# A change to a kernel

A Trainium2 kernel in Tile. Each change is traced through the code before it is run; then its result is given, and at the end why.

## The inputs

From the reference program:

~~~python
D_MODEL = 1024
BATCH = 1
SEQ = 1024
DEPTH = 1
MIX_WIDTH = D_MODEL
POOL_WIDTH = MIX_WIDTH // 2
POOL_WINDOWS = (2, 4, 8, 16)
N_POOL_GROUPS = len(POOL_WINDOWS)
POOL_GROUP_DIM = POOL_WIDTH // N_POOL_GROUPS
RET_WIDTH = MIX_WIDTH - POOL_WIDTH
RET_HEADS = 4
RET_HEAD_DIM = RET_WIDTH // RET_HEADS
RET_CHUNK = 128
ROPE_BASE = 10000.0
IN_WIDTH = POOL_WIDTH + 4 * RET_WIDTH
D_FF = 2816
EPS = 1e-6
kernel_name = "macaron_pool_retention_hybrid"
_drawn_inputs = setup_inputs
def setup_inputs(seed: int = 0) -> dict:
    key = jax.random.key(seed)
    ks = jax.random.split(key, 20)
    f32 = jnp.float32
    def nrm(k, shape, fan_in):
        return jax.random.normal(k, shape, f32) * (fan_in ** -0.5)
    def gain(k, shape):
        return 1.0 + 0.05 * jax.random.normal(k, shape, f32)
    L = DEPTH
    return {
        "x": jax.random.normal(ks[0], (BATCH, SEQ, D_MODEL), f32),
        "ffn1_norm": gain(ks[1], (L, D_MODEL)),
        "ffn1_w1": nrm(ks[2], (L, D_MODEL, D_FF), D_MODEL),
        "ffn1_w3": nrm(ks[3], (L, D_MODEL, D_FF), D_MODEL),
        "ffn1_w2": nrm(ks[4], (L, D_FF, D_MODEL), D_FF),
        "mix_norm": gain(ks[5], (L, D_MODEL)),
        "w_in": nrm(ks[6], (L, D_MODEL, IN_WIDTH), D_MODEL),
        "pool_w": nrm(ks[7], (L, N_POOL_GROUPS, POOL_GROUP_DIM, POOL_GROUP_DIM), POOL_GROUP_DIM),
        "pool_scale": gain(ks[8], (L, POOL_WIDTH)),
        "ret_norm": gain(ks[9], (L, RET_WIDTH)),
        "w_out": nrm(ks[10], (L, MIX_WIDTH, D_MODEL), MIX_WIDTH),
        "ffn2_norm": gain(ks[11], (L, D_MODEL)),
        "ffn2_w1": nrm(ks[12], (L, D_MODEL, D_FF), D_MODEL),
        "ffn2_w3": nrm(ks[13], (L, D_MODEL, D_FF), D_MODEL),
        "ffn2_w2": nrm(ks[14], (L, D_FF, D_MODEL), D_FF),
        "final_norm": gain(ks[15], (D_MODEL,)),
    }
def setup_inputs(seed=0):
    import zlib
    import numpy as np
    out = dict(_drawn_inputs(seed))
    spreads = {}
    factors = {'ret_norm': 3.411, 'ffn2_norm': 3.474}
    for name, (base, spread) in spreads.items():
        noise = np.random.default_rng([zlib.crc32(name.encode()), seed]).standard_normal(out[name].shape)
        drawn = base * np.exp(spread * noise) if base else spread * noise
        out[name] = __import__('jax').numpy.asarray(drawn.astype(out[name].dtype))
    for name, factor in factors.items():
        out[name] = (out[name] * factor).astype(out[name].dtype)
    return out
~~~

## The kernel

This version passes the check below.

~~~python
from collections import deque
from contextlib import ExitStack
from itertools import chain
import concourse.bass as bass
import concourse.tile as tile
from concourse import mybir
from concourse._compat import with_exitstack
F32 = mybir.dt.float32
F32R = mybir.dt.float32r
AF = mybir.ActivationFunctionType
ALU = mybir.AluOpType
PSUM = bass.MemoryType.PSUM
DRAM = bass.MemoryType.DRAM
P = 128
T = 1024
D = 1024
FF = 2816
NK = D // P
NF = FF // P
NP = NF // 2
HT = 512
EPS = 1e-6
HEADS = 4
WINDOWS = (2, 4, 8, 16)
U = 512
PAD = 16
SPARE = 32
LEAD = 4
AHEAD = 3
N_PLAIN = 3
STEPS = (
    ("11", "11", 0, True),
    ("12", "21", 1, True),
    ("s2", "t2", 0, False),
    ("s1", "t1", 2, True),
    ("s3", "t3", 0, False),
    ("s4", "22", 2, False),
    ("22", "t4", 0, False),
)
TS = {"t2": 0, "t1": 1, "t4": 2, "t3": 3}
GS = {"t3": 0, "t1": 1, "t4": 2, "t2": 3}
BLOCKS = {"11": 0, "12": 1, "21": 2, "22": 3}
@with_exitstack
def block(ctx, tc, a):
    nc = tc.nc
    const = ctx.enter_context(tc.tile_pool(name="const", bufs=1))
    edge = ctx.enter_context(tc.tile_pool(name="edge", bufs=1, side="right"))
    nc.vector.memset(edge.tile([P, 248], F32, name="edge")[:, :1], 0.0)
    rp = ctx.enter_context(tc.tile_pool(name="rp", bufs=1))
    wp = ctx.enter_context(tc.tile_pool(name="wp", bufs=3))
    tp = ctx.enter_context(tc.tile_pool(name="tp", bufs=1))
    pp = ctx.enter_context(tc.tile_pool(name="pp", bufs=8, space=PSUM))
    dp = ctx.enter_context(tc.tile_pool(name="dp", bufs=1, space=DRAM))
    ones = const.tile([P, P], F32R, name="ones")
    raw = wp.tile([P, U], F32, name="raw", tag="raw")
    nc.vector.memset(raw[:, :P], 1.0)
    nc.scalar.copy(ones, raw[:, :P])
    cols = const.tile([P, 40], F32, name="cols")
    g_ffn1, g_mix, g_ffn2, g_fin = (cols[:, 8 * i:8 * i + 8] for i in range(4))
    g_ret, s_pool = cols[:, 32:36], cols[:, 36:40]
    invc = const.tile([P, 16], F32, name="invc")
    rcol = const.tile([P, NK], F32, name="rcol")
    nc.vector.memset(const.tile([P, SPARE], F32, name="spare")[:, :1], 0.0)
    def ps(n=HT):
        t = pp.tile([P, HT], F32, name="ps", tag="ps")
        return t[:, :n]
    def split(src, hi, lo):
        nc.scalar.copy(hi, src)
        nc.vector.tensor_tensor(out=lo, in0=src, in1=hi.bitcast(F32), op=ALU.subtract)
    def sub(out, x, y):
        nc.vector.tensor_tensor(out=out, in0=x, in1=y, op=ALU.subtract)
    early = {}
    def fetch(*key, into=None):
        if key not in early:
            raw = wp.tile([P, U], F32, name="raw", tag="raw")
            nc.sync.dma_start(out=raw, in_=a[key[0]][key[1:]])
            early[key] = into or tuple(wp.tile([P, U], F32R, name="w" + p, tag="w" + p) for p in "hl")
            split(raw, *early[key])
    def unit(*key, then=None):
        fetch(*key)
        if then:
            fetch(*then)
        return early.pop(key)
    def mm3(out, l, r, start, stop, chained=False):
        (lh, ll), (rh, rl) = l, r
        nc.tensor.matmul(out, lh, rh, start=start, stop=False, skip_group_check=chained)
        nc.tensor.matmul(out, ll, rh, start=False, stop=False, skip_group_check=chained)
        nc.tensor.matmul(out, lh, rl, start=False, stop=stop, skip_group_check=chained)
    def cut(pair, *idx):
        return tuple(x[idx] for x in pair)
    def blk(pair, i):
        return cut(pair, slice(None), slice(i * P, i * P + P))
    def halves(n=2):
        return [slice(i * T // n, (i + 1) * T // n) for i in range(n)]
    HV = halves()
    temps = [None]
    def short(tag, w, dt=F32):
        return temps[0](tag, dt)[:, :w]
    def rstd(r, n):
        w = r.shape[-1]
        hi, lo = short("n0", w, F32R), short("n1", w, F32R)
        split(r, hi, lo)
        yield
        o = ps(w)
        nc.tensor.matmul(o, ones, hi, start=True, stop=False)
        nc.tensor.matmul(o, ones, lo, start=False, stop=True)
        yield from root(o, r, n)
    def root(o, r, n):
        w = r.shape[-1]
        v = short("n2", w)
        nc.vector.tensor_scalar(out=v, in0=o, scalar1=1.0 / n, scalar2=EPS, op0=ALU.mult, op1=ALU.add)
        yield
        nc.scalar.activation(r, v, AF.Abs_reciprocal_sqrt)
        yield
        s = short("rs", w)
        nc.vector.tensor_tensor(out=s, in0=r, in1=r, op=ALU.mult)
        nc.vector.tensor_tensor(out=s, in0=s, in1=v, op=ALU.mult)
        nc.vector.tensor_scalar(out=s, in0=s, scalar1=-0.5, scalar2=1.5, op0=ALU.mult, op1=ALU.add)
        nc.vector.tensor_tensor(out=r, in0=r, in1=s, op=ALU.mult)
    class Norm:
        def __init__(self, sq):
            self.r = rp.tile([P, T], F32, name="r", tag="r")
            self.sq, self.n = sq, 0
        def add(self, x, sl, first, eng=None):
            w = sl.stop - sl.start
            if first:
                nc.scalar.activation(self.r[:, sl], x, AF.Square)
                return
            self.n += 1
            sq = self.sq(self.n)[:, :w]
            nc.scalar.activation(sq, x, AF.Square)
            (eng or nc.vector).tensor_tensor(out=self.r[:, sl], in0=self.r[:, sl], in1=sq, op=ALU.add)
        def finish(self, sl):
            for _ in rstd(self.r[:, sl], D):
                pass
        def last(self, x, sl, n):
            first = not hasattr(self, "o")
            if first:
                self.o = ps(sl.stop - sl.start)
                nc.tensor.matmul(self.o, ones.bitcast(F32), self.r[:, sl], start=True, stop=False)
            self.n += 1
            sq = self.sq(self.n)[:, :sl.stop - sl.start]
            nc.scalar.activation(sq, x, AF.Square)
            if not first:
                nc.tensor.matmul(self.o, ones.bitcast(F32), self.prev, start=False, stop=False)
            self.prev = sq
            if n == 0:
                nc.tensor.matmul(self.o, ones.bitcast(F32), sq, start=False, stop=True)
                for _ in root(self.o, self.r[:, sl], D):
                    pass
    def scale_split(x, gain, hi, lo):
        nc.scalar.activation(hi, x, AF.Copy, scale=gain)
        nc.vector.scalar_tensor_tensor(
            out=lo, in0=x, scalar=gain, in1=hi.bitcast(F32), op0=ALU.mult, op1=ALU.subtract
        )
    class Weights:
        def __init__(self, sets, into):
            self.into, self.pools = into, None
            self.units, self.tiles = [], []
            for n, (src, names) in enumerate(sets):
                at = len(self.units)
                if names is SEVEN:
                    src, i = src
                    for b, need in (("21", 0), ("11", 0), ("12", 1), ("22", 0)):
                        self.tiles.append(((n, b), at + need, a[src][i, BLOCKS[b]]))
                    self.units += [(n, name, False) for name in SEVEN]
                else:
                    for k, (i, b) in enumerate(names):
                        self.tiles.append(((n, i, b), at + k, a[src][i, BLOCKS[b]]))
                        self.units.append((n, (i, b), n == len(sets) - 1))
            self.last_at = at
            self.raw, self.ready, self.at, self.loaded = {}, {}, 0, 0
            self.n_raw = self.n_slot = 0
        def load(self, upto):
            while self.loaded < len(self.tiles) and self.tiles[self.loaded][1] <= upto:
                key, _, part = self.tiles[self.loaded]
                pool = wp if self.pools is None or self.n_raw % 5 < 3 else self.pools
                self.n_raw += self.pools is not None
                t = self.raw[key] = pool.tile([P, U], F32, name="raw", tag="raw")
                nc.sync.dma_start(out=t, in_=part)
                self.loaded += 1
        def slot(self, kept):
            if kept and self.into and self.at - self.last_at >= 4:
                return self.into(self.at - self.last_at - 4)
            pool = wp if self.pools is None or self.n_slot % 5 < 3 else self.pools
            self.n_slot += 1
            return tuple(pool.tile([P, U], F32R, name="w" + p, tag="w" + p) for p in "hl")
        def make(self):
            n, name, kept = self.units[self.at]
            self.load(self.at + AHEAD)
            key = (n, *name) if isinstance(name, tuple) else (n, name)
            split(self.raw[(n, "s2") if name == "s4" else key], *(pair := self.slot(kept)))
            self.ready[self.at] = pair
            if name in ("11", "12", "s2", "s1"):
                out, x, y = {"11": ("s1", "21", "22"), "12": ("s2", "s1", "11"), "s2": ("s3", "11", "21"),
                             "s1": ("s2", "s2", "12")}[name]
                if name != "s1":
                    self.raw[n, out] = self.pools.tile([P, U], F32, name="S", tag="S")
                nc.vector.tensor_tensor(out=self.raw[n, out], in0=self.raw[n, x], in1=self.raw[n, y], op=ALU.add)
            self.at += 1
        def upto(self, i):
            while self.at <= min(i, len(self.units) - 1):
                self.make()
    PLAIN4 = ("11", "21", "12", "22")
    INNER4 = ("11", "12", "21", "22")
    SEVEN = tuple(s[0] for s in STEPS)
    class Ffn:
        def __init__(self, name, fl, gain, last, into=None):
            self.fl, self.gain = fl, gain
            seq = [("up", i) for i in range(3)]
            for i in range(NP - 2):
                seq += [("down", i), ("up", 2 * i + 3), ("up", 2 * i + 4)]
            self.seq = seq + [("up", NF - 1)]
            sets = []
            for kind, i in self.seq:
                if kind == "up":
                    sets.append((name + "_w13", [(i, b) for b in PLAIN4]) if i < N_PLAIN else ((name + "_w13", i), SEVEN))
                else:
                    sets.append(((name + "_w2s", i), SEVEN))
            sets.append((name + "_w2c", [(i, INNER4[s]) for s, i in last]))
            self.w = Weights(sets, into)
            self.p, self.tt, self.todo, self.held, self.i = {}, {}, deque(), [], 0
        def ctile(self):
            return self.fl.tile([P, 3, HT], F32, name="c", tag="c")
        def otile(self, name="o", dt=F32):
            return self.fl.tile([P, 2, HT], dt, name=name, tag="o", bufs=6)
        def plain(self):
            for c in ("11", "21", "22"):
                self.p[c] = self.fl.tile([P, 2, 4, HT], F32R, name="p" + c, tag="p" + c)
            self.p["12"] = self.fl.tile([P, 2, 4, HT], F32R, name="p12", tag="gt")
        def part(self, c, j):
            if c in TS:
                return self.tt[j][:, 0, TS[c]], self.tt[j][:, 1, TS[c]]
            return self.p[c][:, 0, j], self.p[c][:, 1, j]
        def temps(self):
            f = {}
            def get(tag, dt):
                which = int(tag in ("n0", "n1"))
                if which not in f:
                    f[which] = self.otile("n", (F32, F32R)[which])
                return f[which][:, int(tag in ("n1", "rs"))]
            return get
        def signed(self, out, x, y):
            nc.vector.scalar_tensor_tensor(out=out, in0=x, scalar=-1.0, in1=y, op0=ALU.mult, op1=ALU.subtract)
        def scaled(self, j, load):
            x = self.xs[j] = []
            for dh in range(2):
                d = j + 4 * dh
                t = self.otile("xs")
                nc.scalar.activation(t, load(t, d), AF.Copy, scale=self.gain[:, d:d + 1])
                x.append(t)
        xs = {}
        def sums(self, j):
            x = self.xs[j]
            (x11, x12), (x21, x22) = ((t[:, 0], t[:, 1]) for t in x)
            sub(x22, x22, x12)
            sub(x12, x11, x12)
            self.signed(x11, x22, x11)
            self.signed(x21, x11, x21)
            g = self.tt[j] = tp.tile([P, 2, 4, HT], F32R, name=f"t{j}", tag=f"t{j}")
            for i, t in enumerate(x):
                split(t, g[:, 0, 2 * i:2 * i + 2], g[:, 1, 2 * i:2 * i + 2])
        def next(self, lead=LEAD):
            self.w.upto(self.i)
            pair = self.w.ready.pop(self.i)
            self.i += 1
            return pair
        def after(self, lead=LEAD, n=1):
            self.w.upto(self.i - 1 + lead)
            for _ in range(n + (len(self.todo) > 3)):
                if self.todo:
                    self.todo.popleft()()
        def up_plain(self, fb, r, feed=None, hooks={}):
            acc = {}
            for s, b in enumerate(PLAIN4):
                wu = self.next()
                w, kk = int(b[0]) - 1, int(b[1]) - 1
                if w not in acc:
                    acc[w] = [ps() for _ in HV]
                for k in range(4):
                    kb = 4 * kk + k
                    if feed:
                        feed(4 * s + k)
                    for h in range(2):
                        mm3(acc[w][h], blk(wu, k), self.part(f"{kk + 1}{h + 1}", k), kb == 0, kb == NK - 1)
                    if feed and s == 0 and k < 3:
                        self.w.upto(k + 1)
                if s in hooks:
                    hooks[s]()
                if not feed or s:
                    self.after(LEAD - (s < 2 if feed else 0))
            c, gq, at = self.ctile(), self.gq_of(fb), 2 * (fb % 2)
            def scaled(w):
                for h, sl in enumerate(HV):
                    nc.vector.tensor_tensor(out=gq[:, at + h] if w else c[:, h], in0=acc[w][h], in1=r[:, sl], op=ALU.mult)
            def mult():
                x = gq[:, at:at + 2]
                nc.vector.scalar_tensor_tensor(out=x, in0=x, scalar=-1.0, in1=c[:, 0:2], op0=ALU.mult, op1=ALU.mult)
            self.todo += [lambda: scaled(0), lambda: self.silu(c), lambda: scaled(1), mult]
            self.gated(fb)
        def silu(self, c):
            nc.scalar.activation(c[:, 0:2], c[:, 0:2], AF.Silu)
        def gq_of(self, fb):
            if fb % 2 == 0:
                self.gq = self.fl.tile([P, 4, HT], F32, name="gq", tag="gq")
            return self.gq
        def gated(self, fb):
            gq = self.gq
            n = fb // 2
            if n >= NP - 2:
                def room():
                    tag = ("gt", "p11")[n - NP + 2]
                    self.gl[n] = self.fl.tile([P, 2, 4, HT], F32R, name="gl", tag=tag)
                def two(at):
                    g = self.gl[n]
                    split(gq[:, at:at + 2], g[:, 0, at:at + 2], g[:, 1, at:at + 2])
                if fb % 2 == 0:
                    self.held = [lambda: (room(), two(0))]
                else:
                    self.todo.append(lambda: two(2))
                return
            def first():
                self.gt = self.fl.tile([P, 2, 4, HT], F32R, name="gt", tag="gt")
                self.gp = self.gpool.tile([P, 2, 3, HT], F32R, name="gp", tag="gp")
                split(gq[:, 0], self.gp[:, 0, 0], self.gp[:, 1, 0])
            def t1():
                sub(gq[:, 1], gq[:, 0], gq[:, 1])
                split(gq[:, 1], self.gt[:, 0, 1], self.gt[:, 1, 1])
            def second():
                split(gq[:, 2:4], self.gp[:, 0, 1:3], self.gp[:, 1, 1:3])
            def ts():
                self.signed(gq[:, 3], gq[:, 1], gq[:, 3])
                self.signed(gq[:, 0], gq[:, 3], gq[:, 0])
                self.signed(gq[:, 2], gq[:, 3], gq[:, 2])
            def whole():
                for i in (slice(2, 4), slice(0, 1)):
                    split(gq[:, i], self.gt[:, 0, i], self.gt[:, 1, i])
            if fb % 2 == 0:
                self.held = [first, t1]
            else:
                self.todo += [second, ts, whole]
        gl = {}
        def release(self):
            self.todo += self.held
            self.held = []
        def up(self, fb, r):
            banks, c, gq, at = {}, self.ctile(), self.gq_of(fb), 2 * (fb % 2)
            for name, part, b, opens in STEPS:
                wu = self.next()
                if opens:
                    banks[b] = ps()
                o = banks[b]
                for k in range(4):
                    mm3(o, blk(wu, k), self.part(part, k), opens and k == 0, k == 3, True)
                if name == "11":
                    nc.scalar.copy(c[:, 0], o)
                elif name == "12":
                    nc.vector.tensor_tensor(out=c[:, 0], in0=o, in1=c[:, 0], op=ALU.add)
                elif name == "s2":
                    nc.scalar.copy(c[:, 1], o)
                elif name == "s1":
                    nc.scalar.copy(c[:, 2], o)
                elif name == "s3":
                    nc.vector.tensor_tensor(out=c[:, 2], in0=o, in1=c[:, 2], op=ALU.add)
                    nc.vector.tensor_tensor(out=gq[:, at + 1], in0=c[:, 2], in1=r[:, HV[1]], op=ALU.mult)
                elif name == "s4":
                    nc.vector.tensor_tensor(out=c[:, 1], in0=o, in1=c[:, 1], op=ALU.add)
                    nc.vector.tensor_tensor(out=c[:, 0:2], in0=c[:, 0:2], in1=r.rearrange("p (h t) -> p h t", h=2), op=ALU.mult)
                    self.silu(c)
                else:
                    nc.vector.tensor_tensor(out=gq[:, at], in0=o, in1=r[:, HV[0]], op=ALU.mult)
                    x = gq[:, at:at + 2]
                    nc.vector.tensor_tensor(out=x, in0=x, in1=c[:, 0:2], op=ALU.mult)
                self.after()
            self.gated(fb)
        def down(self, accum=ALU.add):
            g, gp = self.gt, self.gp
            banks, out = {}, {}
            shares = {"11": ("11", True, False), "12": ("11", False, True), "s2": ("12", True, False),
                      "s1": ("22", True, False), "s3": ("22", False, True), "s4": ("12", False, True),
                      "22": ("21", True, True)}
            for name, part, b, opens in STEPS:
                wu = self.next()
                if opens:
                    banks[b] = [ps() for _ in range(4)]
                rhs = (g[:, 0, GS[part]], g[:, 1, GS[part]]) if part in GS else tuple(
                    gp[:, i, ("11", "21", "22").index(part)] for i in range(2))
                q, first, final = shares[name]
                half = -0.5 if q[0] == "1" else 0.5
                if first:
                    out[q] = [self.otile() for _ in range(2)]
                for j in range(4):
                    mm3(banks[b][j], blk(wu, j), rhs, opens, True, True)
                for j in range(4):
                    o, x = banks[b][j], out[q][j // 2][:, j % 2]
                    if first:
                        nc.scalar.activation(x, o, AF.Copy, scale=half)
                    else:
                        nc.vector.scalar_tensor_tensor(out=x, in0=o, scalar=half, in1=x, op0=ALU.mult, op1=ALU.add)
                    if final and j % 2:
                        to = hq[int(q[0]) - 1, int(q[1]) - 1, j - 1:j + 1].rearrange("j p t -> p j t")
                        nc.gpsimd.dma_start(out=to, in_=out[q][j // 2], accum_op=accum)
                self.after()
        def last(self, runs, fill, done):
            y = [self.fl.tile([P, 4, 2, HT], F32, name="y", tag=t) for t in ("p21", "p22")]
            for hs in ([slice(0, 2)] if len(runs) == 1 else [slice(0, 1), slice(1, 2)]):
                for d in range(0, NK, 4 // (2 * (hs.stop - hs.start))):
                    n = 4 // (2 * (hs.stop - hs.start))
                    for h in range(hs.start, hs.stop):
                        nc.sync.dma_start(
                            out=y[d // 4][:, d % 4:d % 4 + n, h], in_=hq[d // 4, h, d % 4:d % 4 + n].rearrange("j p t -> p j t")
                        )
            self.y = y
            y = [y[d // 4][:, d % 4].rearrange("p h t -> p (h t)") for d in range(NK)]
            while self.todo:
                self.todo.popleft()()
            acc, kept = {}, {}
            def share(ri, d, n):
                if (n, d // 2) not in kept:
                    kept[n, d // 2] = self.next()
                    self.w.upto(self.i + LEAD - 2)
                wu = kept[n, d // 2]
                if (ri, d) not in acc:
                    acc[ri, d] = [ps(sl.stop - sl.start) for sl in runs[ri]]
                g = self.gl[NP - 2 + n]
                for o, sl in zip(acc[ri, d], runs[ri]):
                    h, at = sl.start // HT, slice(sl.start % HT, sl.start % HT + sl.stop - sl.start)
                    for f in range(2):
                        mm3(o, blk(wu, 2 * (d % 2) + f), (g[:, 0, 2 * f + h, at], g[:, 1, 2 * f + h, at]), n == f == 0, n == f == 1)
            def finish(ri, d):
                share(ri, d, 1)
                for o, sl in zip(acc.pop((ri, d)), runs[ri]):
                    nc.vector.scalar_tensor_tensor(
                        out=y[d][:, sl], in0=o, scalar=-0.5, in1=y[d][:, sl], op0=ALU.mult, op1=ALU.add
                    )
                done(y, d, ri)
            items = [(ri, d) for ri in range(len(runs)) for d in range(NK)]
            for it in items[:fill]:
                share(*it, 0)
            for it in items[:fill]:
                finish(*it)
            for it in items[fill:]:
                share(*it, 0)
                finish(*it)
    def fl_pool(name):
        return tc.tile_pool(name=name, bufs=1, reuse_waits="tile")
    def wb_pool(name):
        return tc.tile_pool(name=name, bufs=2, reuse_waits="tile", side="right")
    class Extra:
        def __init__(self, pool):
            self.pool = pool
        def tile(self, shape, dt, name, tag):
            return self.pool.tile(shape, dt, name=name, tag=tag, bufs={"raw": 2, "S": 3}.get(tag, 2))
    hq = dp.tile([2, 2, 4, P, HT], F32, name="h_dram", tag="h_dram")
    flp = fl_pool("f1")
    fl = flp.__enter__()
    wbp = wb_pool("wb1")
    f1 = Ffn("f1", fl, g_ffn1, [(s, i) for s in range(4) for i in (NP - 2, NP - 1)])
    f1.w.pools = Extra(wbp.__enter__())
    gpp = fl_pool("gp1")
    f1.gpool = gpp.__enter__()
    nc.scalar.dma_start(out=cols, in_=a["cols"])
    nc.scalar.dma_start(out=invc, in_=a["invc"])
    f1.plain()
    temps[0] = f1.temps()
    sq1 = fl.tile([P, 2, T], F32, name="sq", tag="gq")
    n1 = Norm(lambda n: sq1[:, n % 2])
    xin = [tp.tile([P, 4, 2, HT], F32, name="x", tag=t) for t in ("t3", "t2")]
    xin = [xin[k // 4][:, k % 4] for k in range(NK)]
    def x_load(k):
        nc.sync.dma_start(out=xin[k], in_=a["x"][k // 4, :, k % 4].rearrange("h p t -> p h t"))
    nc.sync.dma_start(out=xin[0][:, 0], in_=a["x"][0, 0, 0])
    def feed1(step):
        if step == 0:
            return
        if step >= NK:
            n1.add(xin[step - NK].rearrange("p h t -> p (h t)"), slice(0, T), step == NK)
            return
        for n in {1: (3,), 2: (4, 5), 3: (6, 7)}.get(step, ()):
            x_load(n)
        x_split(step)
    def x_split(k):
        for h in range(2):
            scale_split(xin[k][:, h], g_ffn1[:, k:k + 1], *f1.part(f"{k // 4 + 1}{h + 1}", k % 4))
    def first_ups(f, r, feed, hooks):
        for fb in range(N_PLAIN):
            f.release()
            f.up_plain(fb, r, None if fb else feed, {s: h for s in range(4) if (h := hooks.get((fb, s)))})
    def finish_both(n, f):
        for sl in HV:
            temps[0] = f.temps()
            n.finish(sl)
    f1.w.upto(0)
    nc.sync.dma_start(out=xin[0][:, 1], in_=a["x"][0, 1, 0])
    x_load(1)
    x_load(2)
    x_split(0)
    def early_hooks(n, f, load):
        hooks = {(1, 0): lambda: finish_both(n, f)}
        for j, at in enumerate(((1, 2), (1, 3), (2, 0), (2, 1))):
            def hook(j=j):
                if j < 3:
                    f.scaled(j, load)
                if j == 2:
                    f.scaled(3, load)
                f.sums(j)
            hooks[at] = hook
        return hooks
    first_ups(f1, n1.r, feed1, early_hooks(n1, f1, lambda t, d: xin[d]))
    def body(f, r, base=None):
        for kind, i in f.seq[N_PLAIN:]:
            if kind == "up":
                f.release()
                f.up(i, r)
            elif i or base is None:
                f.down()
            else:
                f.down(ALU.bypass)
                for q in range(4):
                    nc.gpsimd.dma_start(out=hq[q // 2, q % 2], in_=base[q // 2, q % 2], accum_op=ALU.add, max_dma_last_dim=8192)
    body(f1, n1.r, a["x"])
    um, nm = [], [None]
    def done1(y, d, ri):
        if not um:
            for m in range(4):
                t = tp.tile([P, 2, 2, T], F32R, name=f"um{m}", tag=f"t{m}")
                um.extend((t[:, i, 0], t[:, i, 1]) for i in range(2))
            sq = fl.tile([P, 2, T], F32, name="sq", tag="gq")
            nm[0] = Norm(lambda n: sq[:, n % 2])
        nc.gpsimd.dma_start(out=hq[d // 4, :, d % 4].rearrange("h p t -> p h t"), in_=y[d].rearrange("p (h t) -> p h t", h=2))
        scale_split(y[d], g_mix[:, d:d + 1], um[d][0], um[d][1])
        nm[0].add(y[d], slice(0, T), d == 0)
        if d == 6:
            fetch("w_t", 3, 0)
    f1.release()
    f1.last([HV], 2, done1)
    gpp.__exit__(None, None, None)
    flp.__exit__(None, None, None)
    wbp.__exit__(None, None, None)
    u, r = um, nm[0].r
    cr = tc.tile_pool(name="cr", bufs=1, reuse_waits="tile", side="right")
    cpool = cr.__enter__()
    ma = tc.tile_pool(name="ma", bufs=1, reuse_waits="tile")
    pool = ma.__enter__()
    temps[0] = lambda tag, dt: pool.tile([P, HT], dt, name=tag, tag="t1" if tag == "rs" else tag, bufs=2 if tag == "rs" else 1)
    cat = [None] * 8
    cosr = pool.tile([P, T], F32, name="cosr")
    sinr = pool.tile([P, T], F32, name="sinr")
    r_dram = dp.tile([1, T], F32, name="r_dram", tag="r_dram")
    blks = [("w_t", b, kk) for b in (3, 2, 1, 0, 4, 8, 12, 5, 9, 13, 6, 10, 14, 7, 11, 15) for kk in range(2)]
    follow = dict(zip(blks, blks[1:] + [("w_o", 0, 1)]))
    follow["w_t", 12, 1] = ("w_v", 0, 0)
    follow["w_t", 14, 1] = ("w_v", 1, 0)
    def proj(blk, evac, late=None):
        acc = [ps() for _ in HV]
        for kk in range(2):
            wu = unit("w_t", blk, kk, then=follow["w_t", blk, kk])
            for k in range(4):
                kb = 4 * kk + k
                st = cut(wu, slice(None), slice(k * P, k * P + P))
                for h, sl in enumerate(HV):
                    mm3(acc[h], st, cut(u[kb], slice(None), sl), kb == 0, kb == NK - 1)
                if late and kb in late:
                    late[kb]()
                if kb < NK - 1:
                    yield
        for h, sl in enumerate(HV):
            evac(sl, acc[h])
        yield
    def run(gen, n=None):
        while n is None or n > 0:
            if next(gen, run) is run:
                return
            n = None if n is None else n - 1
    def proj_v(pair):
        vh = pool.tile([P, NK, 256], F32R, name="vh", tag="vh")
        vl = pool.tile([P, NK, 256], F32R, name="vl", tag="vl")
        for t0 in (0, 4):
            acc = [ps(256) for _ in range(4)]
            for q in range(4):
                last = ("w_t", 5 + 2 * pair, 0) if t0 else ("w_v", pair, 0)
                wu = unit("w_v", pair, q, then=("w_v", pair, q + 1) if q < 3 else last)
                for kb in (2 * q, 2 * q + 1):
                    rhs = cut(wu, slice(None), slice(kb % 2 * 256, kb % 2 * 256 + 256))
                    for i, o in enumerate(acc):
                        tb = t0 + i
                        mm3(o, cut(u[kb], slice(None), slice(tb * P, tb * P + P)), rhs, kb == 0, kb == NK - 1)
            for i, o in enumerate(acc):
                tb = t0 + i
                scale_split(o, rcol[:, tb:tb + 1], vh[:, tb], vl[:, tb])
        return vh, vl
    def rope(name):
        n = 2 if name == "q" else 1
        w, bufs = (HT, 3) if name == "q" else (T, 2)
        out = [
            tuple(pool.tile([P, w], F32R, name=name + p, tag=name + p, bufs=bufs) for p in "hl") for _ in range(n)
        ]
        todo = []
        def evac(sl, o):
            e = pool.tile([P, HT], F32, name="e", tag="e", bufs=2)
            f = pool.tile([P, HT], F32, name="f", tag="t1", bufs=2)
            nc.vector.tensor_tensor(out=e, in0=o, in1=cosr[:, sl], op=ALU.mult)
            nc.scalar.copy(f[0:64], o[64:128])
            nc.scalar.copy(f[64:128], o[0:64])
            nc.gpsimd.tensor_tensor(out=f, in0=f, in1=sinr[:, sl], op=ALU.mult)
            nc.gpsimd.tensor_tensor(out=e, in0=e, in1=f, op=ALU.add)
            todo.append((e, cut(out[0], slice(None), sl) if n == 1 else out[sl.start // HT]))
        def late():
            e, pair = todo.pop(0)
            split(e, *pair)
        return out, evac, late
    def gate():
        sg = pool.tile([P, T], F32, name="sg", tag="sg", bufs=2)
        def evac(sl, o):
            nc.vector.tensor_tensor(out=sg[:, sl], in0=o, in1=r[:, sl], op=ALU.mult)
            nc.scalar.activation(sg[:, sl], sg[:, sl], AF.Silu)
        return sg, evac
    acc, parts, decs = {}, {}, {}
    def scores(hd, h, j):
        if hd not in decs:
            decs[hd] = pool.tile([P, T], F32, name="dec", tag="dec", bufs=1)
            nc.sync.dma_start(out=decs[hd], in_=a["decay"][hd])
        q, k = qs[hd][h], ks[hd][0]
        at = max(0, j * P - h * HT)
        n, off = HT - at, h * HT + at - j * P
        s = ps(n)
        mm3(s, cut(k, slice(None), slice(j * P, j * P + P)), cut(q, slice(None), slice(at, HT)), True, True)
        e = pool.tile([P, HT], F32, name="p", tag="t0", bufs=2)[:, :n]
        ph = pool.tile([P, HT], F32R, name="ph", tag="ph", bufs=2)[:, :n]
        pl = pool.tile([P, HT], F32R, name="pl", tag="pl", bufs=2)[:, :n]
        nc.vector.tensor_tensor(out=e, in0=s, in1=decs[hd][:, off:off + n], op=ALU.mult)
        split(e, ph, pl)
        parts[hd, h, j] = (ph, pl), at
    def values(hd, h, j):
        if j == 0:
            acc[hd, h] = ps()
        p, at = parts.pop((hd, h, j))
        vs = slice(hd % 2 * P, hd % 2 * P + P)
        mm3(acc[hd, h][:, at:], cut(vs_of[hd // 2], slice(None), j, vs), p, j == 0, j == 4 * h + 3)
    def close(hd, h):
        if h == 0:
            if hd == HEADS - 1:
                cat[4 + hd] = cat_tile(7)
            else:
                cat[4 + hd] = tuple(cpool.tile([P, T], F32R, name=f"c{p}{hd}") for p in "hl")
        sl, o = HV[h], acc.pop((hd, h))
        y, ro = (pool.tile([P, HT], F32, name=n, tag=n, bufs=b) for n, b in (("y", 1), ("ro", 2)))
        nc.scalar.activation(ro, o, AF.Square)
        nc.vector.scalar_tensor_tensor(
            out=y, in0=o, scalar=g_ret[:, hd:hd + 1], in1=sgs[hd][:, sl], op0=ALU.mult, op1=ALU.mult
        )
        yield from rstd(ro, P)
        nc.vector.tensor_tensor(out=y, in0=y, in1=ro, op=ALU.mult)
        split(y, *cut(cat[4 + hd], slice(None), sl))
    cats = {}
    def cat_tile(i):
        m = i // 2
        if m not in cats:
            cats[m] = tp.tile([P, 2, 2, T], F32R, name=f"cat{m}", tag=f"t{m}")
        return cats[m][:, i % 2, 0], cats[m][:, i % 2, 1]
    pool_dram = dp.tile([4, P, T], F32, name="pool_dram", tag="pool_dram")
    wpu = unit("pool_w")
    def pool_in(gi):
        w = WINDOWS[gi]
        t = pool.tile([P, T + 64], F32, name="pu", tag="vh")
        nc.vector.memset(t[:, 0:PAD], 0.0)
        out = []
        def evac(sl, o):
            nc.vector.tensor_tensor(out=t[:, PAD + sl.start:PAD + sl.stop], in0=o, in1=r[:, sl], op=ALU.mult)
            if sl is not HV[-1]:
                return
            cur, step = t, 1
            for lv in range(gi + 1):
                nxt = pool.tile([P, T + 64], F32, name="pw", tag=("vl", "dec")[lv % 2])
                lo = 2 << lv
                nc.vector.tensor_tensor(
                    out=nxt[:, lo:PAD + T], in0=cur[:, lo:PAD + T], in1=cur[:, lo - step:PAD + T - step], op=ALU.add
                )
                cur, step = nxt, step * 2
            x, s = t[:, PAD:PAD + T], cur[:, PAD:PAD + T]
            nc.vector.tensor_tensor(out=s[:, :w], in0=s[:, :w], in1=invc[:, :w], op=ALU.mult)
            nc.vector.tensor_tensor(out=x[:, :w], in0=s[:, :w], in1=x[:, :w], op=ALU.subtract)
            nc.vector.scalar_tensor_tensor(
                out=x[:, w:], in0=s[:, w:], scalar=1.0 / w, in1=x[:, w:], op0=ALU.mult, op1=ALU.subtract
            )
            hi, lo = tuple(pool.tile([P, T], F32R, name="e" + p, tag="k" + p, bufs=2) for p in "hl")
            split(x, hi, lo)
            out.extend((hi, lo))
        return out, evac
    def pool_out(gi, e):
        for h, sl in enumerate(HV):
            o = ps()
            mm3(o, cut(wpu, slice(None), slice(gi * P, gi * P + P)), cut(e, slice(None), sl), True, True)
            s = pool.tile([P, HT], F32, name="po", tag="t0", bufs=2)
            nc.scalar.activation(s, o, AF.Copy, scale=s_pool[:, gi:gi + 1])
            nc.gpsimd.dma_start(out=pool_dram[gi, :, sl], in_=s)
    es = {}
    begun = []
    for n, gi in enumerate((3, 2, 1, 0)):
        es[gi], ev = pool_in(gi)
        begun.append(proj(gi, ev))
        run(begun[-1], NK - 1)
        if n < 2:
            nm[0].finish(HV[n])
        if n > 0:
            run(chain(*begun))
            begun = []
        if n == 1:
            nc.sync.dma_start(out=cosr, in_=a["cos"])
            nc.sync.dma_start(out=sinr, in_=a["sin"])
            nc.gpsimd.tensor_tensor(out=cosr, in0=cosr, in1=r, op=ALU.mult)
            nc.gpsimd.tensor_tensor(out=sinr, in0=sinr, in1=r, op=ALU.mult)
            nc.sync.dma_start(out=r_dram, in_=r[0:1, :])
            nc.sync.dma_start(out=rcol, in_=r_dram.rearrange("o (c p) -> p (o c)", p=P))
    qs, ks, sgs, vs_of, late_ks = {}, {}, {}, {}, []
    def heads_proj(hd):
        qs[hd], eq, late = rope("q")
        yield from proj(4 + hd, eq)
        ks[hd], ek, late_k = rope("k")
        yield from proj(8 + hd, ek, {5: late, 7: late})
        sgs[hd], eg = gate()
        late_ks.append(late_k)
        yield from proj(12 + hd, eg, {5: late_k})
    first = heads_proj(0)
    pool_out(3, es[3])
    run(first, NK)
    pool_out(2, es[2])
    run(first, NK)
    pool_out(1, es[1])
    run(first)
    vs_of[0] = proj_v(0)
    pool_out(0, es[0])
    wo = {}
    early_kb, rest = (4, 5), (0, 1, 2, 3, 6)
    calls = [(d, kbs) for kbs in (early_kb, rest) for d in range(2)]
    calls += [(2, range(7)), (3, range(7)), (0, (7,)), (1, (7,)), (4, range(NK)), (2, (7,)), (5, range(NK)), (3, (7,))]
    calls += [(6, range(NK)), (7, range(NK))]
    plan = [("w_o", d, n) for d, kbs in calls for n in dict.fromkeys(kb // 4 for kb in kbs)]
    def w_out(d, kbs):
        begun = d in wo
        if not begun:
            wo[d] = [ps() for _ in HV]
        at = None
        for kb in kbs:
            if kb // 4 != at:
                at, wu = kb // 4, unit(*plan.pop(0), then=plan[0] if plan else None)
                if len(plan) > 1 and d > 2:
                    fetch(*plan[1])
            st = cut(wu, slice(None), slice(kb % 4 * P, kb % 4 * P + P))
            for h, sl in enumerate(HV):
                mm3(wo[d][h], st, cut(cat[kb], slice(None), sl), not begun, kb == NK - 1)
            begun = True
            yield
    def pool_back():
        for gi in range(4):
            cat[gi] = cat_tile(gi)
            for sl in HV:
                raw = wp.tile([P, U], F32, name="raw", tag="raw")
                nc.sync.dma_start(out=raw, in_=pool_dram[gi, :, sl])
                split(raw, cat[gi][0][:, sl], cat[gi][1][:, sl])
                yield
    steps = [(hd, h, j) for hd in range(HEADS) for h in range(2) for j in range(4 * (h + 1))]
    closing = []
    fill = heads_proj(1)
    run(fill, 2)
    scores(*steps[0])
    for i, (hd, h, j) in enumerate(steps):
        if h == j == 0:
            if 0 < hd < 3:
                fill = heads_proj(hd + 1)
            elif hd == 3:
                back = pool_back()
                fill = chain(*(w_out(*call) for call in calls[:4]))
        if i + 1 < len(steps):
            scores(*steps[i + 1])
        if h == 0 and j == 2:
            late_ks.pop(0)()
        n = 2 if hd < 3 or i % 12 < 2 else 1
        if hd == 3:
            run(back, n)
        run(fill, n)
        values(hd, h, j)
        for c in closing:
            if c[0][0] == i:
                run(c[1], 1)
                c[0].pop(0)
        closing = [c for c in closing if c[0]]
        if j == 4 * h + 3:
            closing.append(([i + 2, i + 3, i + 4], close(hd, h)))
            run(closing[-1][1], 1)
            if h:
                run(fill)
                if hd == 1:
                    vs_of[1] = proj_v(1)
    fill = chain(w_out(*calls[4]), w_out(*calls[5]))
    run(fill, 3)
    run(closing[0][1], 1)
    run(fill, 1)
    run(closing[0][1])
    run(fill)
    ma.__exit__(None, None, None)
    flp = fl_pool("f2")
    fl = flp.__enter__()
    keep = {}
    def into(n):
        if "t" not in keep:
            keep["t"] = tp.tile([P, 4, 2, U], F32R, name="wk", tag="t1")
        return keep["t"][:, n, 0], keep["t"][:, n, 1]
    order = [(s, NP - 2 + n) for s, n in ((0, 0), (1, 0), (0, 1), (1, 1), (2, 0), (2, 1), (3, 0), (3, 1))]
    f2 = Ffn("f2", fl, g_ffn2, order, into)
    f2.plain()
    sq2 = fl.tile([P, 2, T], F32, name="sq", tag="gq")
    n2 = Norm(lambda n: sq2[:, n % 2])
    hin = {}
    def h_again(x, d):
        nc.gpsimd.dma_start(out=x, in_=hq[d // 4, :, d % 4].rearrange("h p t -> p h t"))
        return x
    for d in range(6):
        hin[d] = f2.otile("h")
        h_again(hin[d], d)
    for d, kbs in calls[6:]:
        run(w_out(d, kbs))
        if kbs[-1] != NK - 1:
            continue
        if not plan and f2.w.loaded == 0 and f2.w.at == 0:
            f2.w.load(1)
        if d in (1, 2):
            hin[5 + d] = f2.otile("h")
            h_again(hin[5 + d], 5 + d)
        for h, sl in enumerate(HV):
            x = hin[d][:, h]
            nc.vector.tensor_tensor(out=x, in0=wo[d][h], in1=x, op=ALU.add)
            scale_split(x, g_ffn2[:, d:d + 1], *f2.part(f"{d // 4 + 1}{h + 1}", d % 4))
        nc.gpsimd.dma_start(out=hq[d // 4, :, d % 4].rearrange("h p t -> p h t"), in_=hin[d])
        n2.add(hin[d].rearrange("p h t -> p (h t)"), slice(0, T), d == 0)
    cr.__exit__(None, None, None)
    wbp = wb_pool("wb2")
    f2.w.pools = Extra(wbp.__enter__())
    gpp = fl_pool("gp2")
    f2.gpool = gpp.__enter__()
    f2.w.upto(2)
    first_ups(f2, n2.r, None, early_hooks(n2, f2, h_again))
    body(f2, n2.r)
    nf = [None]
    def done2(y, d, ri):
        sl = RUNS[ri][0]
        if nf[0] is None:
            sq = fl.tile([P, 4, HT], F32, name="sq", tag="gq")
            nf[0] = Norm(lambda n: sq[:, n % 4])
        if sl.stop == T and d > NK - 3:
            temps[0] = f2.temps()
            nf[0].last(y[d][:, sl], sl, NK - 1 - d)
        else:
            nf[0].add(y[d][:, sl], sl, d == 0)
        for _ in range(1 + ri // 2):
            if gives:
                gives.popleft()()
        if ri and d == 3:
            temps[0] = f2.temps()
            nf[0].finish(RUNS[ri - 1][0])
            gives.extend(lambda k=k, sl=RUNS[ri - 1][0]: give(y, k, sl) for k in range(NK))
        elif ri == len(RUNS) - 1 and d > NK - 3:
            for k in range(NK - 2) if d == NK - 2 else (d - 1, d):
                nc.scalar.activation(y[k][:, sl], y[k][:, sl], AF.Copy, scale=g_fin[:, k:k + 1])
            if d == NK - 1:
                while gives:
                    gives.popleft()()
                n, h = sl.stop - sl.start, slice(sl.start % HT, sl.stop % HT or HT)
                for m in range(4):
                    x = f2.y[m // 2][:, m % 2 * 2:m % 2 * 2 + 2, sl.start // HT, h]
                    nc.vector.tensor_tensor(
                        out=x, in0=x, in1=nf[0].r[:, sl].unsqueeze(1).to_broadcast([P, 2, n]), op=ALU.mult
                    )
                    (nc.sync, nc.scalar)[m % 2].dma_start(
                        out=a["out"][2 * m:2 * m + 2, :, sl].rearrange("k p t -> p k t"), in_=x
                    )
    gives = deque()
    def give(y, k, sl):
        nc.vector.scalar_tensor_tensor(
            out=y[k][:, sl], in0=y[k][:, sl], scalar=g_fin[:, k:k + 1], in1=nf[0].r[:, sl], op0=ALU.mult, op1=ALU.mult
        )
        nc.sync.dma_start(out=a["out"][k, :, sl], in_=y[k][:, sl])
    RUNS = [[HV[0]], [slice(512, 768)], [slice(768, 1024)]]
    f2.release()
    f2.last(RUNS, 4, done2)
    wbp.__exit__(None, None, None)
    gpp.__exit__(None, None, None)
    flp.__exit__(None, None, None)
def _tables(np):
    f = np.float32
    half = 64
    inv = f(1.0) / (f(10000.0) ** (np.arange(0, P, 2, dtype=f) / f(P)))
    ang = np.arange(T, dtype=f)[:, None] * inv[None, :]
    cos, sin = np.cos(ang).astype(f).T, np.sin(ang).astype(f).T
    cos2 = np.concatenate([cos, cos], 0)
    sin2 = np.concatenate([-sin, sin], 0)
    lg = np.log1p(-np.exp2(f(-5.0) - np.arange(HEADS, dtype=f))).astype(f).astype(np.float64)
    rel = np.arange(T)[None, :] - np.arange(P)[:, None]
    dec = np.exp(lg[:, None, None] * np.maximum(rel, 0)[None]) * (rel >= 0)[None] * float(P) ** -0.5
    invc = np.tile((1.0 / np.arange(1, 17)).astype(f)[None], (P, 1))
    return cos2, sin2, dec.astype(f), invc
def _arrange(np, i):
    c = np.ascontiguousarray
    def lhs(w):
        k, n = w.shape
        return c(w.reshape(2, 4, P, n // P, P).transpose(3, 0, 2, 1, 4).reshape(n // P, 2, P, U))
    def w13(w1, w3):
        return c(np.concatenate([lhs(w1), lhs(w3)], 1))
    def w2c(w):
        b = w.reshape(NP, 2, P, 4, 2, P)
        return c(b.transpose(0, 3, 2, 4, 1, 5).reshape(NP, 4, P, U))
    def w2s(w):
        b = w.reshape(NP, 2, P, 2, 4, P)
        return c(b.transpose(0, 3, 1, 2, 4, 5).reshape(NP, 4, P, U))
    w_in = i["w_in"][0]
    pool, q, k, v, g = (w_in[:, 512 * j:512 * j + 512] for j in range(5))
    wt = np.concatenate([lhs(pool), lhs(q), lhs(k), lhs(g)], 0)
    wv = v.reshape(4, 2, P, 2, 256).transpose(3, 0, 2, 1, 4).reshape(2, 4, P, U)
    colv = lambda z: z.reshape(-1, P).T
    cols = np.concatenate(
        [colv(i[n]) for n in ("ffn1_norm", "mix_norm", "ffn2_norm", "final_norm", "ret_norm", "pool_scale")], 1
    )
    cos2, sin2, dec, invc = _tables(np)
    return {
        "x": c(i["x"][0].T.reshape(2, 4, P, 2, HT).transpose(0, 3, 1, 2, 4)),
        "cols": c(cols),
        "f1_w13": w13(i["ffn1_w1"][0], i["ffn1_w3"][0]),
        "f1_w2c": w2c(i["ffn1_w2"][0]),
        "f1_w2s": w2s(i["ffn1_w2"][0]),
        "w_t": c(wt),
        "w_v": c(wv),
        "pool_w": c(i["pool_w"][0].transpose(1, 0, 2).reshape(P, 512)),
        "w_o": lhs(i["w_out"][0]),
        "f2_w13": w13(i["ffn2_w1"][0], i["ffn2_w3"][0]),
        "f2_w2c": w2c(i["ffn2_w2"][0]),
        "f2_w2s": w2s(i["ffn2_w2"][0]),
        "cos": c(cos2),
        "sin": c(sin2),
        "decay": c(dec),
        "invc": c(invc),
    }
def kernel(**inputs):
    import numpy as np
    import concourse.bacc as bacc
    from concourse.bass_utils import run_bass_kernel_spmd
    arrays = _arrange(np, {n: np.asarray(v) for n, v in inputs.items()})
    nc = bacc.Bacc("TRN2", target_bir_lowering=False, num_devices=1, dynamic_dma_scratch_size=4096)
    args = {
        n: nc.dram_tensor(f"in_{n}", v.shape, mybir.dt.from_np(v.dtype), kind="ExternalInput").ap()
        for n, v in arrays.items()
    }
    args["out"] = nc.dram_tensor("out_y", (NK, P, T), F32, kind="ExternalOutput").ap()
    with tile.TileContext(nc) as tc:
        block(tc, args)
    r = run_bass_kernel_spmd(nc, [{f"in_{n}": v for n, v in arrays.items()}], core_ids=[0])
    y = r.results[0]["out_y"]
    return np.ascontiguousarray(y.reshape(D, T).T).reshape(1, T, D)
~~~

## The check

Each version is built for the chip and then run in the instruction-level simulator with its race detector on. The run must end, and the outputs must be finite and agree with the reference within bounds. A version can fail by a data race, a semaphore race, a deadlock, NaN or inf, wrong values, a read of memory that it has not written, or a refusal by the build. The simulator fills memory that was never written with NaN and refuses most reads of bytes that still belong to an earlier tile. Tile gives a tile its slot at its first write; tiles of one tag take their slots in the order in which the code first writes them, while other ready work may be reordered; a deadlock over slots is found when the kernel is built.

## Change 1, to the kernel above

~~~diff
--- before.py
+++ after.py
@@ -296,7 +296,12 @@
             def mult():
                 x = gq[:, at:at + 2]
                 nc.vector.scalar_tensor_tensor(out=x, in0=x, scalar=-1.0, in1=c[:, 0:2], op0=ALU.mult, op1=ALU.mult)
-            self.todo += [lambda: scaled(0), lambda: self.silu(c), lambda: scaled(1), mult]
+            steps = [lambda: scaled(0), lambda: self.silu(c), lambda: scaled(1), mult]
+            if fb:
+                for step in steps:
+                    step()
+            else:
+                self.held0 = steps
             self.gated(fb)
         def silu(self, c):
             nc.scalar.activation(c[:, 0:2], c[:, 0:2], AF.Silu)
@@ -373,7 +378,7 @@
                     nc.vector.tensor_tensor(out=x, in0=x, in1=c[:, 0:2], op=ALU.mult)
                 self.after()
             self.gated(fb)
-        def down(self, accum=ALU.add):
+        def down(self):
             g, gp = self.gt, self.gp
             banks, out = {}, {}
             shares = {"11": ("11", True, False), "12": ("11", False, True), "s2": ("12", True, False),
@@ -399,7 +404,7 @@
                         nc.vector.scalar_tensor_tensor(out=x, in0=o, scalar=half, in1=x, op0=ALU.mult, op1=ALU.add)
                     if final and j % 2:
                         to = hq[int(q[0]) - 1, int(q[1]) - 1, j - 1:j + 1].rearrange("j p t -> p j t")
-                        nc.gpsimd.dma_start(out=to, in_=out[q][j // 2], accum_op=accum)
+                        nc.gpsimd.dma_start(out=to, in_=out[q][j // 2], accum_op=ALU.add)
                 self.after()
         def last(self, runs, fill, done):
             y = [self.fl.tile([P, 4, 2, HT], F32, name="y", tag=t) for t in ("p21", "p22")]
@@ -463,8 +468,9 @@
     nc.scalar.dma_start(out=invc, in_=a["invc"])
     f1.plain()
     temps[0] = f1.temps()
+    n1 = Norm(None)
     sq1 = fl.tile([P, 2, T], F32, name="sq", tag="gq")
-    n1 = Norm(lambda n: sq1[:, n % 2])
+    two = [n1.r, f1.otile("r1").rearrange("p h t -> p (h t)")]
     xin = [tp.tile([P, 4, 2, HT], F32, name="x", tag=t) for t in ("t3", "t2")]
     xin = [xin[k // 4][:, k % 4] for k in range(NK)]
     def x_load(k):
@@ -474,31 +480,49 @@
         if step == 0:
             return
         if step >= NK:
-            n1.add(xin[step - NK].rearrange("p h t -> p (h t)"), slice(0, T), step == NK)
+            square(step - NK)
             return
         for n in {1: (3,), 2: (4, 5), 3: (6, 7)}.get(step, ()):
             x_load(n)
         x_split(step)
+    def square(k):
+        x = xin[k].rearrange("p h t -> p (h t)")
+        if k < 2:
+            nc.scalar.activation(two[k], x, AF.Square)
+        else:
+            sq = sq1[:, k - 2] if k < 4 else f1.otile("sq").rearrange("p h t -> p (h t)")
+            nc.scalar.activation(sq, x, AF.Square)
+            nc.gpsimd.dma_start(out=two[k % 2], in_=sq, accum_op=ALU.add)
     def x_split(k):
         for h in range(2):
             scale_split(xin[k][:, h], g_ffn1[:, k:k + 1], *f1.part(f"{k // 4 + 1}{h + 1}", k % 4))
     def first_ups(f, r, feed, hooks):
         for fb in range(N_PLAIN):
-            f.release()
+            if fb != 1:
+                f.release()
             f.up_plain(fb, r, None if fb else feed, {s: h for s in range(4) if (h := hooks.get((fb, s)))})
     def finish_both(n, f):
+        if n is n1:
+            nc.vector.tensor_tensor(out=two[0], in0=two[0], in1=two[1], op=ALU.add)
         for sl in HV:
             temps[0] = f.temps()
             n.finish(sl)
+        f.held = f.held0 + f.held
+        f.release()
     f1.w.upto(0)
     nc.sync.dma_start(out=xin[0][:, 1], in_=a["x"][0, 1, 0])
     x_load(1)
     x_load(2)
     x_split(0)
-    def early_hooks(n, f, load):
-        hooks = {(1, 0): lambda: finish_both(n, f)}
-        for j, at in enumerate(((1, 2), (1, 3), (2, 0), (2, 1))):
+    def early_hooks(n, f, load, first=False):
+        hooks = {(1, 1): lambda: finish_both(n, f)} if first else {(1, 0): lambda: finish_both(n, f)}
+        for j, at in enumerate(((1, 2), (2, 0), (2, 2), (2, 3))):
             def hook(j=j):
+                if first:
+                    for d in range(3 * j, min(3 * j + 3, NK)):
+                        tc.keep_in_program_order(nc.sync.dma_start(
+                            out=hq[d // 4, :, d % 4].rearrange("h p t -> p h t"), in_=xin[d]
+                        ))
                 if j < 3:
                     f.scaled(j, load)
                 if j == 2:
@@ -506,19 +530,15 @@
                 f.sums(j)
             hooks[at] = hook
         return hooks
-    first_ups(f1, n1.r, feed1, early_hooks(n1, f1, lambda t, d: xin[d]))
-    def body(f, r, base=None):
+    first_ups(f1, n1.r, feed1, early_hooks(n1, f1, lambda t, d: xin[d], True))
+    def body(f, r):
         for kind, i in f.seq[N_PLAIN:]:
             if kind == "up":
                 f.release()
                 f.up(i, r)
-            elif i or base is None:
+            else:
                 f.down()
-            else:
-                f.down(ALU.bypass)
-                for q in range(4):
-                    nc.gpsimd.dma_start(out=hq[q // 2, q % 2], in_=base[q // 2, q % 2], accum_op=ALU.add, max_dma_last_dim=8192)
-    body(f1, n1.r, a["x"])
+    body(f1, n1.r)
     um, nm = [], [None]
     def done1(y, d, ri):
         if not um:
~~~

### Trace

1. Hunks in order.
 - `up_plain`: the four closing steps now run at once for fb 1 and 2. For fb 0 they are stored in `self.held0`. PSUM tag "ps", tags "c" and "gq", and the row `r` are touched.
 - `down`: the `accum` parameter goes, and the DMA into `hq` always adds.
 - Norm setup: `n1 = Norm(None)`, with `two = [n1.r, r1]`, where r1 is a new tile of tag "o" (6 slots).
 - `feed1` and `square`: squares go to `two[0]`, `two[1]`, `sq1`, or new "o" tiles, and accumulate by gpsimd DMA.
 - `first_ups`: the `f.release()` call is skipped at fb 1.
 - `finish_both`: adds `two[1]` into `two[0]`, then after both halves queues `held0 + held`.
 - `early_hooks`: for f1 the finish hook moves from (1, 0) to (1, 1). The scaled/sums hooks move to (1,2), (2,0), (2,2), (2,3). `hq` is stored from `xin`.
 - `body`: the base path with bypass goes.

2. Squares. `feed1` gets step `4 * s + k`, so steps 8 to 15 call `square(0)` to `square(7)`. k = 0 writes all of `n1.r` and k = 1 all of r1. k = 2 and 3 use `sq1[:, 0]` and `sq1[:, 1]`. k = 4 to 7 take four "o" tiles.
 Each later square ends in `nc.gpsimd.dma_start(out=two[k % 2], in_=sq, accum_op=ALU.add)`. The Trainium skill puts accumulate on the GpSimd queue only, which is where this is issued; source and destination are both F32 in SBUF.
 The same skill warns that an accumulate beside another access of the same bytes loses writes unless the earlier DMA's semaphore is waited for. k = 2, 4, 6 share `two[0]` and k = 3, 5, 7 share `two[1]`. They are tracked tile accesses, so Tile puts a wait on each write after the previous one. The seed write precedes the first add. No unwritten byte is read here.

3. Tag "o". r1 plus four square tiles make five, against `bufs=6`. Each half of `finish_both` then asks for two: "n" as F32R and "n" as F32. The first takes slot six. The next waits for a square tile, which frees once its DMA ends, independently of the norm's result. This tag does not lock.

4. Tag "gq". `sq1` is first written at `square(2)`, and `gq` of fb 0 only in the deferred `scaled(1)`. The write order is sq1 then gq, and the DMAs that read sq1 do not depend on gq. That also closes.

5. `hq` contents. The hooks store d = 0 to 2, 3 to 5 and 6 to 7 for j = 0, 1, 2; for j = 3 the range is `range(9, 8)`, empty. All eight blocks are written once. The adding `down` in `body` comes later in code, through tracked accesses of `hq`, so the residual base replaces the removed base DMA.
 For j = 2 the stores of 6 and 7, and `f.scaled(2)` and `f.scaled(3)`, stand before `f.sums(2)`, which takes "t2" from the second xin tile. `f.sums(3)` takes "t3" after all reads of xin[0..3]. The layout `h p t -> p h t` agrees with `xin[d]` of shape [P, 2, 512]. `tc.keep_in_program_order` has no printed definition; nothing is concluded from it.

6. PSUM banks, by hand. The question is whether the later finish hook still finds a bank. `pp` has `bufs=8`, and every `ps()` is `[P, HT]` F32, one 2 KiB bank.
 fb 0: `PLAIN4 = ("11", "21", "12", "22")` with `w = int(b[0]) - 1`. s = 0 opens `acc[0]`, two banks. s = 1 opens `acc[1]`, two more. Total 4.
 The only readers of these four are `scaled(0)` and `scaled(1)`, each `in0=acc[w][h], in1=r[:, sl]`. With fb = 0 they now sit in `self.held0`; nothing puts them in `todo` until `finish_both` ends.
 fb 1: s = 0 opens two banks, total 6. s = 1 opens two more, total 8, and their first matmuls are traced inside the k loop. Only after that loop does `if s in hooks: hooks[s]()` run.

7. The hook at (1, 1) is `finish_both(n1, f1)`. It adds the two rows, then `n.finish(HV[0])` runs `rstd`. After the split that generator does `o = ps(w)` and `nc.tensor.matmul(o, ones, hi, start=True, stop=False)`. This is the ninth tile of tag "ps" to be first written, with eight slots in the pool.

8. Which of the eight can be freed? fb 0's `acc[0][0]` needs `scaled(0)` to read `r[:, HV[0]]`. In code that read is traced after `f.release()` at the end of `finish_both`, so it must follow root's writes into `r`. Root reads `v`, computed from `o`, the ninth tile.
 `acc[0][1]` and both of `acc[1]` need the same row, HV[0] or HV[1]; the HV[1] half is finished after HV[0] and asks for a "ps" tile too.
 fb 1's banks are read only at the end of `up_plain(1)`, by `for step in steps: step()`, again against `r`; they also still need the s = 2 and s = 3 matmuls.
 So the ninth bank waits for a bank whose release waits for `r`, which waits for the ninth bank.

9. Could reordering escape? Tiles of one tag are first written in code order, so the rstd tile follows fb 1's `acc[1]` on every schedule. Moving other ready work ahead frees nothing, because all eight readers depend on `r`. The cycle does not depend on timing.
 By contrast, the hook at (1, 0) stands at 6 banks and leaves two for rstd. f2 keeps that placement through `first=False`, so only f1 is affected.

10. Remaining places. In f2, `f.held0` is set by fb 0 before its hook at (1, 0), so the name exists. Skipping release at fb 1 leaves `held = [first, t1]` from fb 0, which `finish_both` puts after `held0`, so gq is written before it is split. `gated(1)` appends its steps to `todo` later. No other fault appears.

11. Weighing: the squares' accumulating DMAs close on tracked waits, and the `hq` base closes on order. The bank count does not: eight held accumulators and a ninth request whose result all eight need, on every schedule. The forecast is a slot deadlock over "ps" found while the kernel is built.

Verdict before the run: it deadlocks (chance of passing: 3 in 100).

### Result

The version deadlocked.

~~~text
DeadlockException: Deadlock detected!
Tile wh_587 (needed by I-589, InstTensorCopy from kernel.py::68) is waiting for a slot of tag 'wh' (without tag= or offset=, a tile's tag is its name) of pool 'wb1' (bufs=2); all of that tag's slots are held by wh_350, wh_411.
Tile ps_384 (needed by I-385, InstMatmult from kernel.py::105) is waiting for a slot of tag 'ps' (without tag= or offset=, a tile's tag is its name) of pool 'pp' (bufs=8); all of that tag's slots are held by ps_127, ps_128, ps_188, ps_189, ps_322, ps_323, ps_354, ps_355.
Tile wh_682 (needed by I-684, InstTensorCopy from kernel.py::68) is waiting for a slot of tag 'wh' (without tag= or offset=, a tile's tag is its name) of pool 'wp' (bufs=3); all of that tag's slots are held by wh_462, wh_493, wh_550.
Tile raw_893 (needed by I-894, InstDMACopy from kernel.py::180) is waiting for a slot of tag 'raw' (without tag= or offset=, a tile's tag is its name) of pool 'wp' (bufs=3); all of that tag's slots are held by raw_460, raw_717, raw_719.
Tile raw_749 (needed by I-750, InstDMACopy from kernel.py::180) is waiting for a slot of tag 'raw' (without tag= or offset=, a tile's tag is its name) of pool 'wb1' (bufs=2); all of that tag's slots are held by raw_458, raw_747.
If the tiles on a line above must be live at the same time, raise bufs= for their tag or give some of them another tag.
  line 973, in kernel: with tile.TileContext(nc) as tc:
~~~

## Trying a fix

Steps 6 to 9 found it: ps_384 is the ninth bank, ps_127, ps_128, ps_188, ps_189 are fb 0's, and ps_322, ps_323, ps_354, ps_355 fb 1's. The (1, 1) placement set it off; the repair requests rstd's bank before `acc[1]` opens, here at (1, 0).

~~~diff
--- before.py
+++ after.py
@@ -516,5 +516,5 @@
     x_split(0)
     def early_hooks(n, f, load, first=False):
-        hooks = {(1, 1): lambda: finish_both(n, f)} if first else {(1, 0): lambda: finish_both(n, f)}
+        hooks = {(1, 0): lambda: finish_both(n, f)}
         for j, at in enumerate(((1, 2), (2, 0), (2, 2), (2, 3))):
             def hook(j=j):
~~~

At (1, 0) six banks are held and the two halves take the remaining two, each freed by `root`. Then fb 0's closing steps can read `r` before fb 1 writes tag "c". Tag "o" still closes, since the square tiles depend only on their DMAs. The remaining risk is a second fault behind the deadlock, in the accumulating DMAs or in `tc.keep_in_program_order`; the DMAs looked sound, so a pass is likely. Chance of passing: 85 in 100.

The patched version passed the check.

The run confirms that finishing the norm at (1, 0) removes the deadlock, and that no second fault hid behind it in the simulator; the patched version was not run on a chip. The patch cures the fault for the check. It gives up the later finish hook, one weight block of room for the squares' accumulating DMAs. `f2` already finishes at (1, 0), so no other place needs mending. The hunks kept from the change passed together, and none was tested alone.

## Why change 1 failed

A bank is freed only after its last read, so a routine that needs a bank of its own must ask for it while the pool still has one that does not wait on its result. The rule comes from `bufs=8` of `pp` and from the reads of `r` in `scaled`. Before the change the hook at (1, 0) protected these lines: it ran before the second pair of fb 1 was opened, with two banks free.

On a chip. The build stops while the instructions are being ordered, so no program exists and nothing reaches a chip.

The trace in hindsight. The forecast before the run was right, and steps 6 to 9 decided it. Step 9's comparison with (1, 0) holds too: the patched version returns to that placement and builds.

The patched version keeps the accumulating squares, the "o" tiles, the `hq` stores and `held0`, so its pass settles those doubts for the simulator. `tc.keep_in_program_order` has no printed definition, and step 5 rightly rested nothing on it.

To carry over. When a change defers the readers of open accumulators or moves a routine that itself needs a PSUM tile, count the banks held at the exact trip where it now runs. Then check whether any of those banks can be freed without that routine's result.
